# A change to a kernel

A Trainium2 kernel in raw Bass. Each change is traced through the code before it is run; then its result is given, and at the end why.

## The inputs

From the reference program:

~~~python
D_MODEL = 1024
BATCH = 1
SEQ = 1024
DEPTH = 1
DEC_BATCH = 1
DEC_SEQ = 32
PAST_LEN = 256
CHUNK = 64
Q_BLOCK = 128
N_HEADS = 8
QK_NOPE = 64
QK_ROPE = 32
V_HEAD = 64
KV_LORA = 256
Q_LORA = 768
D_ATTN = N_HEADS * V_HEAD
D_CONV = 512
CONV_W = 3
D_MIX = D_ATTN + D_CONV
D_IN_PROJ = Q_LORA + KV_LORA + QK_ROPE + 3 * D_CONV
D_FF = ((8 * D_MODEL + 3 * 256 - 1) // (3 * 256)) * 256
ROPE_THETA = 10000.0
EPS = 1e-6
SM_SCALE = (QK_NOPE + QK_ROPE) ** -0.5
kernel_name = "hybrid_mla_shortconv_streaming_step"
_drawn_inputs = setup_inputs
def setup_inputs(seed: int = 0) -> dict:
    key = jax.random.key(seed)
    ks = jax.random.split(key, 24)
    def nrm(k, shape, s):
        return jax.random.normal(k, shape, jnp.float32) * s
    return {
        "x_prompt": nrm(ks[0], (BATCH, SEQ, D_MODEL), 1.0),
        "x_sample": nrm(ks[1], (DEC_BATCH, DEC_SEQ, D_MODEL), 1.0),
        "c_prompt": nrm(ks[2], (BATCH, D_MODEL), 1.0),
        "c_sample": nrm(ks[3], (DEC_BATCH, D_MODEL), 1.0),
        "cache_kv_latent": nrm(ks[4], (DEPTH, DEC_BATCH, PAST_LEN, KV_LORA), 1.0),
        "cache_k_rope": nrm(ks[5], (DEPTH, DEC_BATCH, PAST_LEN, QK_ROPE), 1.0),
        "state_conv": nrm(ks[6], (DEPTH, DEC_BATCH, CONV_W - 1, D_CONV), 0.5),
        "w_ada": nrm(ks[7], (DEPTH, D_MODEL, 6 * D_MODEL), 0.5 * D_MODEL ** -0.5),
        "b_ada": nrm(ks[8], (DEPTH, 6 * D_MODEL), 0.02),
        "norm_mix_g": 1.0 + nrm(ks[9], (DEPTH, D_MODEL), 0.02),
        "w_in": nrm(ks[10], (DEPTH, D_MODEL, D_IN_PROJ), D_MODEL ** -0.5),
        "q_norm_g": 1.0 + nrm(ks[11], (DEPTH, Q_LORA), 0.02),
        "w_uq": nrm(ks[12], (DEPTH, Q_LORA, N_HEADS * (QK_NOPE + QK_ROPE)), Q_LORA ** -0.5),
        "kv_norm_g": 1.0 + nrm(ks[13], (DEPTH, KV_LORA), 0.02),
        "w_ukv": nrm(ks[14], (DEPTH, KV_LORA, N_HEADS * (QK_NOPE + V_HEAD)), KV_LORA ** -0.5),
        "conv_w": nrm(ks[15], (DEPTH, CONV_W, D_CONV), CONV_W ** -0.5),
        "conv_b": nrm(ks[16], (DEPTH, D_CONV), 0.02),
        "w_out": nrm(ks[17], (DEPTH, D_MIX, D_MODEL), D_MIX ** -0.5),
        "norm_ffn_g": 1.0 + nrm(ks[18], (DEPTH, D_MODEL), 0.02),
        "w_gate": nrm(ks[19], (DEPTH, D_MODEL, D_FF), D_MODEL ** -0.5),
        "w_up": nrm(ks[20], (DEPTH, D_MODEL, D_FF), D_MODEL ** -0.5),
        "w_down": nrm(ks[21], (DEPTH, D_FF, D_MODEL), D_FF ** -0.5),
        "final_norm_g": 1.0 + nrm(ks[22], (D_MODEL,), 0.02),
    }
def setup_inputs(seed=0):
    import zlib
    import numpy as np
    out = dict(_drawn_inputs(seed))
    spreads = {}
    factors = {'cache_kv_latent': 3.052,
     'cache_k_rope': 6.111,
     'state_conv': 3.357,
     'q_norm_g': 8.0,
     'w_uq': 2.837,
     'conv_b': 8.0,
     'norm_ffn_g': 8.0,
     'final_norm_g': 2.815}
    for name, (base, spread) in spreads.items():
        noise = np.random.default_rng([zlib.crc32(name.encode()), seed]).standard_normal(out[name].shape)
        drawn = base * np.exp(spread * noise) if base else spread * noise
        out[name] = __import__('jax').numpy.asarray(drawn.astype(out[name].dtype))
    for name, factor in factors.items():
        out[name] = (out[name] * factor).astype(out[name].dtype)
    return out
~~~

## The kernel

This version passes the check below. Parts that the changes do not touch are left out, as marked.

~~~python
from contextlib import ExitStack
import numpy as np
import concourse.bass as bass
from concourse import mybir
F32 = mybir.dt.float32
F32R = mybir.dt.float32r
ALU = mybir.AluOpType
ACT = mybir.ActivationFunctionType
AX_X = mybir.AxisListType.X
P = 128
D = 1024
KD = D // P
S = 1024
SD = 32
T = S + SD
# ... lines 16 to 19 left out
HEADS = 8
NOPE, ROPE, VH = 64, 32, 64
HALF = ROPE // 2
# ... lines 23 to 25 left out
NJ = DCONV // P
# ... lines 27 to 32 left out
SCALE = float(NOPE + ROPE) ** -0.5
# ... lines 34 to 40 left out
V_BADA, V_NMIX, V_QG, V_KVG, V_CW, V_CB, V_FFN, V_FIN, V_C, V_ST, V_END = (
    0, 48, 56, 62, 64, 76, 80, 88, 96, 112, 120)
SH1, SC1, G1, SH2, SC2, G2 = (8 * n for n in range(6))
# ... lines 44 to 49 left out
G_CONV = 1
# ... lines 51 to 57 left out
G_XB = G_NQ + 1
HT = T // 2
HQ = HT // 2
KH = KD // 2
# ... lines 62 to 65 left out
RING = 3
ENTRIES, PRODUCTS, KEPT_ACT, KEPT_DVE = 18, 22, 7, 15
# ... lines 68 to 79 left out
MAX_BANK = (6, 6, 6, 6, 6, 7, 7, 6, 7)
MAX_SLOTS = {(0, 0): (0,), (0, 1): (1,), (1, 0): (2,), (1, 1): (3,), (2, 0): (4, 5, 6), (2, 1): (7, 8)}
TURN_SLOT = (3, 0)
ROWS = (5, 6, 7, 8, 4, 3, 2, 1, 0)
LATE_SPLIT = 256
LATE_FINISH = (2, 4, 6, 8, 10, 12)
# ... lines 86 to 97 stand in the diff
    return [c == w and k in range(a, b) for w, a, b in ADA_LOADS].index(True)
def key_tile(v):
    return (v * P, P) if v < 10 else (S + PAST, SD)
def value_bank(v):
    return (v + NCH) % 6
def build(nc, x_prompt, x_sample, c_prompt, c_sample, cache_kv_latent, cache_k_rope, state_conv,
# ... lines 104 to 107 left out
    with ctx:
        U = T * 4
        start = nc.sbuf_base
        ctx.enter_context(nc.sbuf_tensor("arena", [P, ARENA // 4], F32))
        def at(name, shape, dt, off):
            size = 4 * int(np.prod(shape[1:]))
            assert off % 32 == 0 and off + size <= ARENA, (name, off, size)
            return nc.alloc_sbuf_tensor_at(name, shape, dt, offset=ARENA0 + off)
        ARENA0 = -(-start // 32) * 32
        X = at("X", [P, KD, T], F32, 0)
        RAW = at("RAW", [P, 2, KD * P], F32, 8 * U)
        WH = at("WH", [P, 2, KD * P], F32R, 8 * U + 8192)
        WL = at("WL", [P, 2, KD * P], F32R, 8 * U + 16384)
        o = 8 * U + 24576
        COS = at("COS", [P, T], F32, o)
        SIN = at("SIN", [P, T], F32, o + U)
        IDENT = at("IDENT", [P, P], F32, o + 2 * U)
        ONES = at("ONES", [P, P], F32, o + 2 * U + 512)
        VEC = at("VEC", [P, P], F32, o + 2 * U + 1024)
        CS = at("CS", [P, KD, 32], F32, 8 * U + 24576 + 4096)
        MOD = at("MOD", [P, 48, 2], F32, o + 2 * U + 1600)
        A1 = at("A1", [P, 2, KD], F32, o + 2 * U + 1984)
# ... lines 130 to 135 left out
        MS = at("MS", [P, UNITS + 7], F32, o + 2 * U + 2304)
        RT = at("RT", [P, UNITS + 7], F32, o + 2 * U + 2368)
        ZERO = RT[:, UNITS + 6:UNITS + 7]
        EPSC = RT[:, UNITS + 5:UNITS + 6]
        B = o + 2 * U + 2432
        HH = at("HH", [P, KD, T], F32R, B)
# ... lines 142 to 148 stand in the diff
        VR = at("VR", [P, P], F32, B + 24 * U + 36864)
        AROW = at("AROW", [P, 4 * P], F32, B + 65536)
        UU = at("UU", [P, T + 2], F32, B + 24 * U)
        CC = at("CC", [P, T], F32, B + 24 * U + 4256)
        BB = at("BB", [P, T], F32, B + 25 * U + 4256)
        GG = at("GG", [P, T + 4], F32, B + 26 * U + 4256)
        ADA = at("ADA", [P, 2, KD, 2 * P], F32, B + 28 * U + 4256)
        ACC = at("ACC", [P, 2, 2, 2 * P], F32, 8 * U + 24576)
        SEL = at("SEL", [P, 4, P], F32, B + 28 * U + 20640)
        MSUM = at("MSUM", [P, 16, 16], F32, ARENA - 1024)
        SEL2 = at("SEL2", [P, 2], F32, 8 * U + 24576 + 8192)
        FULL = [at(f"FULL{n}", [P, T], F32, B + 24 * U + (0, 4256)[n]) for n in range(2)]
# ... lines 161 to 181 left out
        WQRH = [at("WQRH0", [P, KQ, HEADS * HALF], F32R, 6 * U), at("WQRH1", [P, KQ, HEADS * HALF], F32R, B + 44032)]
        WQRL = [at("WQRL0", [P, KQ, HEADS * HALF], F32R, 6 * U + 3072),
                at("WQRL1", [P, KQ, HEADS * HALF], F32R, B + 44032 + 3072)]
        WQNH = at("WQNH", [P, NJ, KQ, 2 * NOPE], F32R, B + 44032 + 6144)
        WQNL = [at(f"WQNL{j}", [P, KQ, 2 * NOPE], F32R, (B + 27136, 6 * U)[j // 2] + 3072 * (j % 2)) for j in range(NJ)]
# ... lines 187 to 195 left out
        SUMS = [at("SUMS0", [P, T], F32, B + 12416), at("SUMS1", [P, T], F32, B + 24 * U)]
        PSM = at("PSM", [P, 2, 3 * SD], F32, B + 16640)
        o = B + 24 * U + 5248
        QF = at("QF", [P, T], F32, o)
# ... lines 200 to 230 left out
        EH = at("EH", [P, RING, KH * P], F32R, 8 * U + 12288)
        EL = at("EL", [P, RING, KH * P], F32R, 8 * U + 18432)
# ... lines 233 to 239 left out
        PS = ctx.enter_context(nc.psum_tensor("PS", [P, 8, 512], F32))
# ... lines 241 to 257 left out
        ada_row_full = sem("ada_row_full")
        ada_row_kept = sem("ada_row_kept")
        ada_turned = sem("ada_turned")
# ... lines 261 to 264 left out
        mod_kept = sem("mod_kept")
        scales_ready = sem("scales_ready")
        w_hi = sem("w_hi")
        w_lo = sem("w_lo")
# ... lines 269 to 273 left out
        h_scaled = sem("h_scaled")
        h_full_dve = sem("h_full_dve")
        h_full_act = sem("h_full_act")
        h_hi = sem("h_hi")
        h_lo = sem("h_lo")
# ... lines 279 to 366 left out
        ada0_loaded = [sem(f"ada0_loaded{n}") for n in range(len(ADA_LOADS))]
# ... lines 368 to 375 left out
        wada = w_ada[0].rearrange("(k p) m -> p k m", p=P)
# ... lines 377 to 445 left out
        def _(sp):
            sp.dma_start(IDENT[:], c_ident).then_inc(ident_loaded, 16)
            for n, (a, b) in enumerate(X_LOADS):
                c = min(b, KD)
                sp.dma_start(XR[:, a:c], x_prompt[0, a * P:c * P, :].rearrange("(u p) d -> p u d", p=P))\
                    .then_inc(x_loaded[n], 16)
# ... lines 452 to 461 stand in the diff
            sp.wait_ge(vec_full, 1)
            def load_ada(n, col):
                sp.dma_start(ADA[:, n % 2], wada[:, :, bass.ds(col, 2 * P)]).then_inc(ada_loaded[n % 2], 16)
            def load_slot(s, src, k=KD, dyn=0):
                sp.wait_ge(w_lo, 2 * dyn + (s + 1))
                sp.dma_start(raw(s, k), src).then_inc(raw_loaded[s % 2], 16)
# ... lines 468 to 480 left out
            sp.wait_ge(w_lo, S_KR + 1)
            for q, done in ((0, kr_half_loaded), (1, raw_loaded[S_KR % 2])):
                sp.dma_start(raw(S_KR)[:, :, 32 * q:32 * q + HALF],
                             win[:, :, C_KR + q * HALF:C_KR + (q + 1) * HALF]).then_inc(done, 16)
# ... lines 485 to 487 left out
            for n in range(KQ):
                load_slot(S_CQ + n, win[:, :, n * P:(n + 1) * P])
                if n == 0:
# ... lines 491 to 494 left out
                    sp.wait_ge(ada_turned, 6)
# ... lines 496 to 567 left out
            def load_half(s, src, k, freed, i=0):
                if freed:
                    sp.wait_ge(entry_lo, ENTRIES * i + freed)
                sp.dma_start(weight_half(s).rearrange("p (k m) -> p k m", k=k), src).then_inc(half_loaded[s % RING], 16)
# ... lines 572 to 590 left out
            for p, n in enumerate(ROWS):
                sp.wait_ge(rows_kept, UNITS + p + 1)
                dst = y_prompt[0, n * P:(n + 1) * P, :] if n < KD else y_sample[0]
                sp.dma_start(dst, ORW[0:P if n < KD else SD, p % 4]).then_inc(y_stored[p % 4], 16)
# ... lines 595 to 600 left out
        def _(pe):
# ... lines 602 to 614 left out
            def gather_sums(bank, first, end):
# ... lines 616 to 621 left out
                mm.then_inc(ada_turned, 1)
            def begin_slot(s, dyn=0):
                pe.wait_ge(w_lo, 2 * dyn + (s + 3))
            def begin_group(g, dyn=0):
                pe.wait_ge(ps_free[g % 2], dyn + (g // 2 + 1))
# ... lines 627 to 641 left out
            def cut(pair, first=0):
                return [{k: buf[:, first + k, :] for k in range(buf.shape[1] - first)} for buf in pair]
            def weights_of(s, k=KD, m=0):
                return [{n: w[:, n, m * P:(m + 1) * P] for n in range(k)} for w in hi_lo(s, k)]
            def total(g, ss, tiles_summed):
                pe.wait_ge(summed, tiles_summed)
                begin_group(g)
# ... lines 649 to 652 left out
            def token_totals(bank, col, ss, tiles_summed):
                pe.wait_ge(summed, tiles_summed)
                for n in range(UNITS):
                    r = P if n < KD else SD
                    mm = pe.matmul(PS[0:r, bank, col + n:col + n + 1], ss[:, n * P:n * P + r], ONES[:, 0:1],
                                   start=True, stop=True)
                mm.then_inc(totals_ready, 1)
            def spread(g, norm):
                pe.wait_ge(tok_rstd, norm)
                begin_group(g)
                for n in range(UNITS):
                    r = P if n < KD else SD
                    mm = pe.matmul(PS[:, NCH * (g % 2) + n // 4, (n % 4) * P:(n % 4) * P + r],
                                   RT[0:r, n:n + 1].broadcast_to([r, P]), IDENT[0:r, 0:r], start=True, stop=True)
                mm.then_inc(ps_full[g % 2], 1)
            def ada_row(c, q):
# ... lines 669 to 675 stand in the diff
            def turn_row(n, c):
                pe.wait_ge(ada_row_kept, n + 1)
                for m in range(4):
                    mm = pe.matmul(PS[:, 6, 2 * (4 * c + m):2 * (4 * c + m) + 2], AROW[:, m * P:(m + 1) * P], SEL2[:],
# ... lines 680 to 716 stand in the diff
                begin_group(G_CONV + n, 3 * i)
                product(G_CONV + n, weights_of(n), h, range(KD))
            for n in range(2, 6):
                conv_group(n)
            with pe.Fori(1, 2) as i:
                for n in range(6):
                    conv_group(n, i)
            y = cut((YH, YL))
            begin_slot(S_COUT)
            for m in range(2):
                begin_group(G_COUT + m)
# ... lines 728 to 735 left out
            for n in range(1, 4):
                begin_slot(S_COUT + n)
                for m in range(2):
                    g = G_COUT + 2 * n + m
                    begin_group(g)
                    product(g, weights_of(S_COUT + n, NJ, m), y, range(NJ))
            for n in range(KKV):
                begin_slot(S_CKV + n)
# ... lines 744 to 831 left out
            def score_maxima(h, slot):
                for n in MAX_SLOTS.get(slot, ()):
# ... lines 834 to 840 left out
                    if t < KD:
                        for c in range(0, P * (t + 1), 512):
                            w = min(512, P * (t + 1) - c)
                            bank = MAX_BANK[n] + c // 512
# ... lines 845 to 940 left out
            def ao_step(g, k, first, last):
                t, m = divmod(g, KD)
                wh, wl = (ao_weights(m, part)[:, k * P:(k + 1) * P] for part in range(2))
# ... lines 944 to 986 left out
            def block_step(s, e, operand, k, first, last, ends):
                wh, wl = EH[:, e % RING, k * P:(k + 1) * P], EL[:, e % RING, k * P:(k + 1) * P]
# ... lines 989 to 1058 left out
            def last_down():
                i = NG - 1
                done = KEPT_DVE * i + 4
                pe.wait_ge(a_split, 2 * i + 2)
                for m in range(KD):
                    if m % 2 == 0:
                        pe.wait_ge(entry_lo, ENTRIES * i + (9 + m // 2))
                    pe.wait_ge(kept_dve, done - 4 if m == 0 else done - 3 if m == 1 else done - 1 if m == 2 else done + m - 3)
# ... lines 1067 to 1079 left out
                for j in range(2 * KD):
                    last, m = divmod(j, KD)
                    lo, hi = ((LATE_SPLIT, HT), (0, LATE_SPLIT))[last]
                    pe.wait_ge(kept_dve, done + 5 + j // 2 if j < 4 else done + 5 + j)
# ... lines 1084 to 1092 left out
                    if m % 2 == 1 and j < 2 * KD - 1:
                        if m == 1:
                            pe.wait_ge(kept_dve, done + KD * (last + 1))
                        turn(j // 2)
                pe.wait_ge(kept_dve, done + 3 * KD)
                for u in range(7, UNITS):
                    turn(u)
            def first_step(n, b, k):
                t, q = divmod(n, 4)
                wh, wl = (w[:, k * P:(k + 1) * P] for w in first_entry(2 * q + b))
# ... lines 1103 to 1142 left out
        def _(act):
            def split_hi(s, g, dyn=0, dyn_g=0):
                wait_loaded(act, s, dyn)
                wait_filled(act, g, dyn_g)
                act.activation(WH[:, s % 2, :], RAW[:, s % 2, :], ACT.Copy).then_inc(w_hi, 1)
            act.dma_start(VR[V_BADA:V_NMIX, :], b_ada[0].rearrange("(j p) -> j p", p=P)).then_inc(vec_loaded, 16)
            for row, src in ((V_NMIX, norm_mix_g[0]), (V_QG, q_norm_g[0]), (V_KVG, kv_norm_g[0]),
                             (V_CB, conv_b[0]), (V_FFN, norm_ffn_g[0]), (V_FIN, final_norm_g),
                             (V_C, c_prompt[0]), (V_C + KD, c_sample[0])):
                n = src.shape[0] // P
                act.dma_start(VR[row:row + n, :], src.rearrange("(j p) -> j p", p=P)).then_inc(vec_loaded, 16)
# ... lines 1154 to 1156 left out
            for n in range(UNITS):
# ... lines 1158 to 1165 left out
                if n == 5:
                    act.wait_ge(vec_ready, 1)
                    act.activation(CS[:, :, 0:2].rearrange("p k s -> p s k"),
                                   VEC[:, V_C:V_C + 2 * KD].rearrange("p (s k) -> p s k", s=2), ACT.Silu)\
                        .then_inc(cond_ready, 1)
            act.wait_ge(tok_var, 1)
            act.activation(MS[:, 0:UNITS], MS[:, 0:UNITS], ACT.Sqrt).then_inc(tok_dev, 1)
            def keep_row(n, c):
                act.wait_ge(ada_row_full, n + 1)
# ... lines 1175 to 1199 stand in the diff
            def root(ss, g):
                wait_kept(act, g)
                act.activation(ss[:], ss[:], ACT.Sqrt).then_inc(dev_ready, 1)
            def keep(g, dst, dyn=0):
                wait_filled(act, g, dyn)
                act.activation(in_chunks(dst), chunks(g), ACT.Copy).then_inc(ps_free[g % 2], 1)
            def begin_sums(n, dyn=0):
                act.wait_ge(ada_loaded[n % 2], 8 * dyn + 16 * (n // 2 + 1))
                act.wait_ge(acc_summed, dyn + (n + 1))
                for st in range(2):
                    act.activation(ACC[:, n % 2, st, :], ADA[:, n % 2, 0, :], ACT.Identity, bias=ZERO,
                                   scale=CS[:, 0, st:st + 1]).then_inc(acc_begun, 1)
            begin_sums(0)
            with act.Fori(0, 2) as i:
                for n in range(6):
                    j, q = divmod(n, 3)
                    begin_sums(n + 1, 6 * i)
                    split_hi(n + 2, G_CONV + n, 3 * i, 3 * i)
                    act.wait_ge((y_full, y_lo, y_full)[q], 2 * i + (j + 1))
                    keep(G_CONV + n, (UU[:, 0:T], CC[:], BB[:])[q], 3 * i)
# ... lines 1220 to 1222 left out
            for n in range(KKV):
                if n == 1:
# ... lines 1225 to 1227 left out
                    act.activation(hi_lo(S_KR)[0][:, :, 0:KRW], raw(S_KR)[:, :, 0:KRW], ACT.Copy)\
                        .then_inc(w_hi, 1)
# ... lines 1230 to 1244 left out
            def keep_rows(u):
                r, dst, kdst = (slice(0, P), lat_p, kr_p) if u < KD else (slice(0, SD), lat_s, kr_s)
# ... lines 1247 to 1255 left out
                act.dma_start(dst[0, 0, t, :], LO[r, u % 2]).then_inc(rows_stored[u % 2], 16)
# ... lines 1257 to 1299 left out
            def exponentials(h, i):
# ... lines 1301 to 1309 left out
                if i < KD:
                    nq = S - P * i
                    act.activation(PP[:, n % 2, 0:nq], PS[:, b:b + 2, :].rearrange("p b q -> p (b q)")[:, 0:nq], ACT.Exp,
                                   scale=SCALE).then_inc(exp_done, 1)
# ... lines 1314 to 1317 left out
            def keep_output(h, part):
# ... lines 1319 to 1321 left out
                src = PS[:, (4, 5, 4)[part], 0:t.stop - t.start]
# ... lines 1323 to 1326 left out
                act.activation(SUMS[j % 2][rows, t], src[VH * (1 - e):VH * (2 - e), :], ACT.Copy).then_inc(o_kept, 1)
# ... lines 1328 to 1345 left out
            def square(t, m):
                act.wait_ge(ao_kept, KD * t + m + 1)
                if m == 0:
                    dst = SS3[t][:]
                else:
                    dst = SQ3[:, m % 2, :]
                    if m >= 3 or t == 1:
                        act.wait_ge(summed, 7 + 7 * t + max(0, m - 2))
                act.activation(dst, X[:, m, t * HT:(t + 1) * HT], ACT.Square).then_inc(squared, 1)
# ... lines 1355 to 1372 left out
            def round_block(e, src, i=0):
                if e >= RING:
                    act.wait_ge(product_full, PRODUCTS * i + used_after(e - RING))
                dst = EH[:, e % RING, :]
                act.activation(dst if len(src.shape) == 2 else dst.rearrange("p (k c) -> p k c", k=2), src, ACT.Copy)\
# ... lines 1378 to 1393 left out
                    round_weights(n, ORDER[n], e, s, c, i)
            def modulate(src, m, t):
                act.wait_ge(n2_scaled, KD * t + m + 1)
                for st, c in ((0, slice(0, HT)),) if t == 0 else ((0, slice(0, S - HT)), (1, slice(S - HT, HT))):
                    ins = act.activation(src[:, c], src[:, c], ACT.Identity,
                                         bias=MOD[:, SH2 + m, st:st + 1], scale=A2[:, st, m:m + 1])
# ... lines 1400 to 1406 stand in the diff
                    token_root_half(2)
                for q in ((), (0,), (1, 2), (3, 4), (5, 6), (7,), (), ())[m]:
                    src = (N11, N21)[q // KH][:, q % KH, :]
                    modulate(src, q, 0)
                    act.wait_ge(n2_full, q + 1)
                    round_operand(("B11", "B21")[q // KH], q % KH, src)
# ... lines 1413 to 1465 left out
            def keep_product(dst, s, full, i=0):
                act.wait_ge(product_full, PRODUCTS * i + full)
                act.activation(dst, slot(s), ACT.Copy).then_inc(kept_act, 1)
# ... lines 1469 to 1530 left out
        def _(dve):
            dve.sem_inc(w_lo, 2)
# ... lines 1533 to 1543 left out
            for n in range(UNITS):
# ... lines 1545 to 1549 left out
                if n == 2:
                    dve.wait_ge(vec_full, 1)
                    dve.tensor_copy(VEC[:, 0:V_END], PS[:, 7, 0:V_END]).then_inc(vec_ready, 1)
            def add_square(ss, sq, sums, done=0):
                dve.wait_ge(squared, sums)
                dve.wait_ge(summed, done)
                dve.tensor_tensor(ss[:], ss[:], sq, ALU.add).then_inc(summed, 1)
            dve.wait_ge(square_summed, UNITS)
            dve.tensor_scalar(MS[:, 0:UNITS], MS[:, 0:UNITS], 1.0 / D, EPS, ALU.mult, ALU.add).then_inc(tok_var, 1)
            dve.wait_ge(tok_dev, 1)
            dve.reciprocal(RT[:, 0:UNITS], MS[:, 0:UNITS]).then_inc(tok_rstd, 1)
            def token_rstd(norm):
                dve.wait_ge(totals_ready, norm - 1)
                dve.tensor_scalar(MS[:, 0:KD], PS[:, 7, 0:KD], 1.0 / D, EPS, ALU.mult, ALU.add)
                dve.tensor_scalar(MS[0:SD, KD:UNITS], PS[0:SD, 7, KD:UNITS], 1.0 / D, EPS, ALU.mult, ALU.add)\
                    .then_inc(tok_var, 1)
                dve.wait_ge(tok_dev, norm)
                dve.reciprocal(RT[:, 0:UNITS], MS[:, 0:UNITS]).then_inc(tok_rstd, 1)
            def variance(ss, g, width):
                wait_filled(dve, g)
                dve.tensor_scalar(in_chunks(ss[:]), chunks(g), 1.0 / width, EPS, ALU.mult, ALU.add)\
                    .then_inc(ps_free[g % 2], 1)
            def invert(ss, n):
# ... lines 1573 to 1584 stand in the diff
                    ins = dve.tensor_tensor(MOD[:, first:first + n, st].rearrange("p (c m) -> p c m", m=2), src[:, :, st, :],
                                            VEC[:, first:first + n].rearrange("p (c m) -> p c m", m=2), ALU.add)
                ins.then_inc(mod_kept, 1)
                dve.wait_ge(mod_kept, done)
            def scales(a, sc, gain):
                for st in range(2):
                    dve.scalar_tensor_tensor(a[:, st, :], MOD[:, sc:sc + KD, st], 1.0, VEC[:, gain:gain + KD],
                                             ALU.add, ALU.mult).then_inc(scales_ready, 1)
            dve.wait_ge(vec_ready, 1)
            def scale_tokens(k):
                dve.tensor_tensor(XN[:, k, :], X[:, k, :], PS[:, 0:NCH, :].rearrange("p n c -> p (n c)")[:, 0:T],
                                  ALU.mult).then_inc(h_scaled, 1)
            def split_lo(s, dyn=0):
                dve.wait_ge(w_hi, 2 * dyn + (s + 1))
                dve.tensor_tensor(WL[:, s % 2, :], RAW[:, s % 2, :], WH[:, s % 2, :].bitcast(F32), ALU.subtract)\
                    .then_inc(w_lo, 1)
            dve.wait_ge(cond_ready, 1)
            dve.wait_ge(ident_loaded, 16)
            dve.tensor_reduce(SEL2[:], IDENT[:].rearrange("p (j s) -> p s j", j=4)[:, 0:2, :], AX_X, ALU.add)\
# ... lines 1604 to 1620 stand in the diff
                        ins = dve.tensor_scalar(FULL[k % 2][:, t], XN[:, k, t], A1[:, st, k:k + 1],
                                                MOD[:, SH1 + k, st:st + 1], ALU.mult, ALU.add)
                    ins.then_inc(h_full_dve, 1)
                    dve.wait_ge(h_full_dve, len(set(range(k + 1)) - set(FULL_BY_ACT)))
                else:
                    dve.wait_ge(h_full_act, FULL_BY_ACT.index(k) + 1)
# ... lines 1627 to 1632 stand in the diff
                    for st in range(2):
                        if k == 1:
                            dve.wait_ge(acc_begun, 2 * dyn + (2 * n + st + 1))
                        else:
                            dve.wait_ge(acc_step, 12 * dyn + (12 * n + 2 * k - 3 + st))
                        dve.scalar_tensor_tensor(acc[:, st, :], ada[:, k, :], CS[:, k, st:st + 1], acc[:, st, :],
                                                 ALU.mult, ALU.add).then_inc(acc_step if k < KD - 1 else acc_ready, 1)
                if ks[-1] == KD - 1:
# ... lines 1641 to 1643 left out
                    dve.tensor_reduce(sums, acc.rearrange("p s (b i) -> p (s b) i", i=32), AX_X, ALU.add,
                                      apply_transpose=True).then_inc(acc_summed, 1)
            dve.memset(GG[:, 0:CW - 1], 0.0)
            def conv_half(i, first):
                for n in range(6):
                    if n == 0 and first:
                        accumulate(n, 0, range(0, KH))
                        split_lo(n + 2)
# ... lines 1652 to 1654 left out
                    if n % 3 < 2:
                        split_lo(n + 2, 3 * i)
# ... lines 1657 to 1663 left out
                    dve.tensor_copy(GG[:, S + 2:S + 4],
                                    VEC[:, V_ST:V_END].rearrange("p (r j) -> p r j", r=CW - 1)[:, :, bass.ds(j, 1)]
                                    .rearrange("p r a -> p (r a)"))
                    dve.tensor_tensor(GG[:, 2:S + 2], CC[:, 0:S], UU[:, 0:S], ALU.mult)
                    dve.tensor_tensor(GG[:, S + 4:], CC[:, S:T], UU[:, S:T], ALU.mult).then_inc(gated, 1)
# ... lines 1669 to 1671 left out
                    taps = [VEC[:, bass.ds(V_CW + NJ * w + j, 1)] for w in range(CW)]
                    dve.tensor_scalar(UU[:], GG[:, 0:T + 2], taps[0], VEC[:, bass.ds(V_CB + j, 1)],
                                      ALU.mult, ALU.add).then_inc(conv_step, 1)
                    for w in (1, 2):
                        dve.wait_ge(conv_step, 3 * j + w)
                        dve.scalar_tensor_tensor(UU[:], GG[:, w:T + 2 + w], taps[w], UU[:], ALU.mult, ALU.add)\
                            .then_inc(conv_step, 1)
                    split_lo(n + 2, 3 * i)
                    wait_kept(dve, g, 3 * i)
                    dve.wait_ge(conv_step, 3 * j + 3)
                    dve.tensor_tensor(CC[:, 0:S], BB[:, 0:S], UU[:, 0:S], ALU.mult)
                    dve.tensor_tensor(CC[:, S:T], BB[:, S:T], UU[:, S + 2:T + 2], ALU.mult).then_inc(y_full, 1)
                    dve.wait_ge(y_full, j + 2)
                    dve.tensor_copy(tile_of(YH, j), CC[:]).then_inc(y_hi, 1)
                    dve.wait_ge(y_hi, j + 1)
                    dve.tensor_tensor(tile_of(YL, j), CC[:], tile_of(YH, j).bitcast(F32), ALU.subtract)\
                        .then_inc(y_lo, 1)
            conv_half(0, True)
            with dve.Fori(1, 2) as i:
# ... lines 1691 to 1697 stand in the diff
                for src, t, st in streams(g):
                    dst = X[:, m, t] if isinstance(m, int) else X[:, bass.ds(m, 1), t].rearrange("p a t -> p (a t)")
                    if t.start == 0:
                        dst = dst.rearrange("p (n c) -> p n c", n=2)
                    scalar = MOD[:, gate + m, st:st + 1] if isinstance(m, int) else \
                        MOD[:, bass.ds(m + gate, 1), st:st + 1].rearrange("p a s -> p (a s)")
                    ins = dve.scalar_tensor_tensor(dst, src, scalar, dst, ALU.mult, ALU.add)
                ins.then_inc(ps_free[g % 2], 1)
            for n in range(4):
# ... lines 1707 to 1711 left out
                if n < 3:
                    split_lo(S_COUT + n + 2)
            dve.memset(KR[0:64, :], 0.0).then_inc(zeroed, 1)
            dve.memset(SSQ[:], 0.0).then_inc(zeroed, 1)
            split_lo(S_CKV + 1)
            dve.wait_ge(w_hi, S_KR + 1)
            kr = hi_lo(S_KR)[0]
            dve.tensor_tensor(kr[:, :, KRW:P], raw(S_KR)[:, :, 0:KRW], kr[:, :, 0:KRW].bitcast(F32), ALU.subtract)\
                .then_inc(w_lo, 1)
            split_lo(S_KR + 1)
# ... lines 1722 to 1728 stand in the diff
            dve.wait_ge(k_rope_part, 1)
            dve.tensor_tensor(in_chunks(CQ[0:KRW, KQ - 1, :]), in_chunks(CQ[0:KRW, KQ - 1, :]),
                              chunks(g, slice(0, KRW)), ALU.add).then_inc(ps_free[g % 2], 1)
            wait_kept(dve, g)
            lo, up = slice(0, HALF), slice(32, 32 + HALF)
            parts = ((slice(0, S), 0), (slice(S, T), PAST))
            for dst, wide, rows, src_rows, table in (
                    (KR, 1, lo, lo, COS), (TR, 0, lo, up, SIN), (KR, 1, up, lo, SIN), (TR, 0, up, up, COS)):
                for t, off in parts:
                    ins = dve.tensor_tensor(dst[rows, t.start + off * wide:t.stop + off * wide],
                                            CQ[src_rows, KQ - 1, t], table[src_rows, t], ALU.mult)
            ins.then_inc(k_rope_part, 1)
            dve.wait_ge(k_rope_part, 2)
            for rows, op in ((lo, ALU.subtract), (up, ALU.add)):
# ... lines 1743 to 1747 left out
            def rest_rotary(q):
                c = NOPE + q * HALF
                hi, lo = (w[q][:].rearrange("p k (h c) -> p k h c", h=HEADS) for w in (WQRH, WQRL))
                dve.wait_ge(wq_rotary, q + 1)
                dve.tensor_tensor(lo, wq[:, :, :, c:c + HALF], hi.bitcast(F32), ALU.subtract).then_inc(wq_rotary_lo, 1)
            def rest_query(j):
                hi, lo = (w.rearrange("p k (e c) -> p k e c", e=2) for w in (WQNH[:, j], WQNL[j][:]))
                dve.wait_ge(wqn_ready, j + 1)
                dve.tensor_tensor(lo, wq[:, :, 2 * j:2 * j + 2, 0:NOPE], hi.bitcast(F32), ALU.subtract).then_inc(wqn_lo, 1)
            for n in range(KQ):
# ... lines 1758 to 1761 left out
                if n == 1:
                    for f in range(KKV):
                        for t in (slice(0, S), slice(S, T)):
                            dve.scalar_tensor_tensor(CKV[:, f, t], CKV[:, f, t], VEC[:, V_KVG + f:V_KVG + f + 1],
                                                     SSK[:, t], ALU.mult, ALU.mult).then_inc(lat_ready, 1)
# ... lines 1767 to 1773 left out
                dve.tensor_tensor(CQL[:, n, :], CQ[:, n, :], CQH[:, n, :].bitcast(F32), ALU.subtract).then_inc(cq_lo, 1)
                dve.wait_ge(summed, n + 1)
                dve.tensor_tensor(SSQ[:], SSQ[:], SQ2[:], ALU.add).then_inc(summed, 1)
# ... lines 1777 to 1788 left out
            for buf in (QROT[:, 0, :], QROT[:, 1, :], SIN[:], COS[:]):
                dve.tensor_tensor(buf, buf, SSQ[:], ALU.mult).then_inc(q_rope_step, 1)
            wait_filled(dve, G_XB)
            dve.wait_ge(q_rope_step, 4)
            ins = dve.tensor_tensor(in_chunks(QF[:]), chunks(G_XB), in_chunks(SIN[:]), ALU.mult)
            ins.then_inc(q_part, 1)
            dve.wait_ge(q_part, 1)
            dve.tensor_tensor(QROT[:, 0, :], QROT[:, 0, :], QF[:], ALU.subtract).then_inc(q_rope_step, 1)
# ... lines 1797 to 1800 left out
            dve.tensor_tensor(QROT[:, 1, :], QROT[:, 1, :], QF[:], ALU.add).then_inc(q_rope_step, 1)
# ... lines 1802 to 1807 left out
            def rest_latents(count, t):
                dve.wait_ge(kv_hi, count)
                dve.tensor_tensor(LATL[:, :, t], LAT[:, :, t], LATH[:, :, t].bitcast(F32), ALU.subtract).then_inc(kv_lo, 1)
            for j in range(NJ):
# ... lines 1812 to 1815 left out
                if j == 0:
# ... lines 1817 to 1820 left out
                    dve.tensor_tensor(WKNL[:].rearrange("p k j (e c) -> p (k j e) c", e=2), wkv[:, :, 0:NOPE],
                                      hi.bitcast(F32), ALU.subtract).then_inc(kv_lo, 1)
                    hi = WVH[:].rearrange("p k (h c) -> p (k h) c", h=HEADS)
                    dve.wait_ge(kv_hi, 2)
                    dve.tensor_tensor(wkv_lo[:, :, NOPE:], wkv[:, :, NOPE:], hi.bitcast(F32), ALU.subtract).then_inc(kv_lo, 1)
# ... lines 1826 to 1837 left out
            def maxima(h, n):
# ... lines 1839 to 1843 left out
                first = 512 * (MAX_BANK[n] - 6) + (384 if t == 0 else 0)
                src = PS[0:nq, 6:8, :].rearrange("p b k -> p (b k)")[:, first:first + nk]
                dve.reduce_max(MX[0:nq, h % 2, t:t + 1], src, AX_X).then_inc(max_ready, 1)
# ... lines 1847 to 1862 left out
            def invert_sums(j):
                dve.wait_ge(o_kept, 6 * j + 6)
                for n in range(4):
                    c = slice(n * (T // 4), (n + 1) * (T // 4))
                    ins = dve.reciprocal(SUMS[j % 2][:, c], SUMS[j % 2][:, c])
# ... lines 1868 to 1900 left out
            def rest_ao(m):
                dve.wait_ge(aw_hi, m + 1)
                hi, lo = (ao_weights(m, part).rearrange("p (k c) -> p k c", k=NJ) for part in range(2))
                dve.tensor_tensor(lo, ao_block(m), hi.bitcast(F32), ALU.subtract).then_inc(aw_lo, 1)
            def invert_last_sums(t):
                dve.wait_ge(o_kept, 3 * HEADS - 1 + t)
                for n in range(2):
                    c = slice(t * HT + n * HQ, t * HT + (n + 1) * HQ)
                    ins = dve.reciprocal(SUMS[1][:, c], SUMS[1][:, c])
# ... lines 1910 to 1919 left out
            def add_half(t, m):
# ... lines 1921 to 1925 left out
                if t == 0:
                    dst = X[:, m, 0:HT].rearrange("p (n c) -> p n c", n=2)
                    ins = dve.scalar_tensor_tensor(dst, slot(s), MOD[:, G1 + m, 0:1], dst, ALU.mult, ALU.add)
                else:
                    for src, c, st in ((PS[:, 2 * s, 0:HQ], slice(HT, HT + HQ), 0),
                                       (PS[:, 2 * s + 1, 0:S - HT - HQ], slice(HT + HQ, S), 0),
                                       (PS[:, 2 * s + 1, S - HT - HQ:HQ], slice(S, T), 1)):
                        ins = dve.scalar_tensor_tensor(X[:, m, c], src, MOD[:, G1 + m, st:st + 1], X[:, m, c],
# ... lines 1934 to 1994 left out
            def scale_half(m, t):
                if m == 0:
                    dve.wait_ge(rstd_spread, t + 1)
                if t == 0:
                    dst = (N11, N21)[m // KH][:, m % KH, :]
                else:
                    dst = (N12, N22)[m // KH][:, m % KH, :]
                dve.tensor_tensor(dst, X[:, m, t * HT:(t + 1) * HT], rstd_row(), ALU.mult).then_inc(n2_scaled, 1)
            def rest_first(q):
                src = (N11, N21)[q // KH][:, q % KH, :]
# ... lines 2005 to 2059 left out
            def times_up(m, t, kept_d, gated, i=0):
                dve.wait_ge(silu_done, 3 * i + gated)
                dve.wait_ge(kept_dve, KEPT_DVE * i + kept_d)
                dve.tensor_tensor(part(SG, m, t), part(SG, m, t), part(UP, m, t), ALU.mult).then_inc(up_done, 1)
            def rest_gated_rows(m, done):
                dve.wait_ge(a_rounded, done + m + 1)
                dve.tensor_tensor(AL[:, m, :], SG[:, m, :], AH[:, m, :].bitcast(F32), ALU.subtract).then_inc(a_split, 1)
            def add_down(m, full, i=0):
                dve.wait_ge(product_full, PRODUCTS * i + full)
                b = 4 * (1 - m % 2)
                for src, t, st in ((PS[:, b:b + 3, 0:HQ], slice(0, 3 * HQ), 0),
                                   (PS[:, b + 3, 0:S - 3 * HQ], slice(3 * HQ, S), 0),
                                   (PS[:, b + 3, S - 3 * HQ:HQ], slice(S, T), 1)):
                    dst = X[:, m, t]
                    if t.start == 0:
                        dst = dst.rearrange("p (n c) -> p n c", n=3)
                    ins = dve.scalar_tensor_tensor(dst, src, MOD[:, G2 + m, st:st + 1], dst, ALU.mult, ALU.add)
                ins.then_inc(kept_dve, 1)
# ... lines 2078 to 2126 left out
            def up(last, i):
# ... lines 2128 to 2145 left out
                dve.tensor_tensor(part(SG, 1, 0), part(SG, 1, 0), slot(2), ALU.mult).then_inc(kept_dve, 1)
# ... lines 2147 to 2162 left out
            dve.tensor_tensor(E3L[:].rearrange("p (k c) -> p k c", k=2), down_block(3, 4),
                              E3H[:].rearrange("p (k c) -> p k c", k=2).bitcast(F32), ALU.subtract).then_inc(entry_lo, 1)
            def add_last(m):
                dve.wait_ge(product_full, PRODUCTS * (NG - 1) + 9 + m)
                s = (1, 0, 3, 2)[m % 4]
                for src, c, st in ((PS[:, 2 * s, 0:HQ], slice(HT, HT + HQ), 0),
                                   (PS[:, 2 * s + 1, 0:S - HT - HQ], slice(HT + HQ, S), 0),
                                   (PS[:, 2 * s + 1, S - HT - HQ:HQ], slice(S, T), 1)):
                    ins = dve.scalar_tensor_tensor(X[:, m, c], src, MOD[:, G2 + m, st:st + 1], X[:, m, c],
                                                   ALU.mult, ALU.add)
                ins.then_inc(kept_dve, 1)
            def add_late(j):
                last, m = divmod(j, KD)
                lo, hi = ((LATE_SPLIT, HT), (0, LATE_SPLIT))[last]
                dve.wait_ge(product_full, PRODUCTS * (NG - 1) + 9 + KD + j)
                dve.scalar_tensor_tensor(X[:, m, lo:hi], PS[:, LATE_BANKS[j % 4], 0:hi - lo], MOD[:, G2 + m, 0:1],
                                         X[:, m, lo:hi], ALU.mult, ALU.add).then_inc(kept_dve, 1)
            def finish_rows(u):
# ... lines 2181 to 2186 left out
                dve.scalar_tensor_tensor(ORW[0:r, u % 4, :], turned(u), RT[0:r, u:u + 1], GF[0:r], ALU.mult, ALU.mult)\
# ... lines 2188 to 2190 left out
            dve.wait_ge(tables_loaded, 48)
            for j in range(2 * KD):
                add_late(j)
                if j in LATE_FINISH:
                    finish_rows(LATE_FINISH.index(j))
            for u in range(len(LATE_FINISH), UNITS):
# ... lines 2197 to 2202 stand in the diff
            for a in range(4):
                rows = slice(32 * a, 32 * a + 32)
                for c in range(4):
                    ins = pool.tensor_copy(SEL[rows, c, 32 * c:32 * c + 32], IDENT[rows, rows])
            ins.then_inc(key_ends_set, 1)
            pool.wait_ge(wq_scaled, KQ)
# ... lines 2209 to 2288 left out
~~~

## The check

Each version is built for the chip and then run in the instruction-level simulator with its race detector on. The run must end, and the outputs must be finite and agree with the reference within bounds. A version can fail by a data race, a semaphore race, a deadlock, NaN or inf, wrong values, a read of memory that it has not written, or a refusal by the build. The simulator fills memory that was never written with NaN and refuses most reads of bytes that still belong to an earlier tile. The race detector takes semaphore waits and drains, with what follows from them, as order. Queue order serves between TensorE's matmuls and transposes, except in the row-tile case below; on another engine it does not order a compute instruction's write after an earlier compute instruction's read, whatever the distance. It also counts as data races, when nothing orders them, two engines on one PSUM bank and 32-partition quadrant, reads included; two matmuls from different row tiles of one tiling mode into one bank and quadrant; and two Pool instructions in which different Q7 cores both read or both write the same 16 partitions, the cores being counted from each operand's start partition. A wait on an engine's compute instruction covers its earlier compute instructions. Most reads of SBUF or PSUM bytes last written under another tensor's name are refused, padding included.

## Change 1, to the kernel above

~~~diff
--- before.py
+++ after.py
@@ -86,12 +86,12 @@
 LATE_BANKS = (2, 3, 0, 1)
 Q_GROUP = (0, 1, 0, 0)
 K_GROUP = (1, 1, 0, 1)
-FULL_BY_ACT = (3, 6)
+FULL_BY_ACT = (1, 3, 6)
 SQUARES = KKV + KQ + 2 * KD
 X_LOADS = ((0, 1), (1, 3), (3, 5), (5, 7), (7, 9))
-ADA_LOADS = ((0, 0, 4), (0, 4, 8), (1, 0, 4), (1, 4, 8), (2, 0, 8), (3, 0, 4), (3, 4, 8))
+ADA_LOADS = ((0, 0, 4), (0, 4, 8), (2, 0, 4), (2, 4, 8), (1, 0, 8), (3, 0, 4), (3, 4, 8))
 LATE = 3
-ADA_BANK = (4, 5, 7, 3)
+ADA_BANK = (4, 7, 5, 7)
 def x_load(u):
     return [u in range(*r) for r in X_LOADS].index(True)
 def ada_load(c, k):
@@ -142,7 +142,7 @@
         HL = at("HL", [P, KD, T], F32R, B + 8 * U)
         YH = at("YH", [P, NJ, T], F32R, B + 16 * U)
         YL = at("YL", [P, NJ, T], F32R, B + 20 * U)
-        ADA0 = at("ADA0", [P, KD, 16 * P], F32, B)
+        ADA0 = [at(f"ADA0_{c}", [P, KD, 4 * P], F32, B + (0, 4 * U, 8 * U, 12 * U)[c]) for c in range(4)]
         XN = at("XN", [P, KD, T], F32, B + 16 * U)
         XJ = at("XJ", [P, D], F32, B + 16 * U)
         XR = at("XR", [P, UNITS, D], F32, B + 24 * U)
@@ -452,10 +452,10 @@
                 if b > KD:
                     sp.dma_start(XR[0:SD, KD], x_sample[0]).then_inc(x_loaded[n], 16)
             for n, (c, a, b) in enumerate(ADA_LOADS):
-                if (c, a) == (3, 0):
+                if (c, a) == (1, 0):
                     for s, col in ((0, C_U), (1, C_GC)):
                         sp.dma_start(raw(s), win[:, :, col:col + P]).then_inc(raw_loaded[s], 16)
-                sp.dma_start(ADA0[:, a:b, c * 4 * P:(c + 1) * 4 * P], wada[:, a:b, c * 4 * P:(c + 1) * 4 * P])\
+                sp.dma_start(ADA0[c][:, a:b], wada[:, a:b, c * 4 * P:(c + 1) * 4 * P])\
                     .then_inc(ada0_loaded[n], 16)
             sp.wait_ge(x_turned, UNITS)
             sp.wait_ge(square_summed, UNITS)
@@ -669,7 +669,7 @@
                 pe.wait_ge(ada0_loaded[ada_load(c, q * KH)], 16)
                 for k in range(q * KH, (q + 1) * KH):
                     j = k % 4
-                    mm = pe.matmul(PS[32 * j:32 * (j + 1), ADA_BANK[c], :], CS[:, k, :], ADA0[:, k, c * 4 * P:(c + 1) * 4 * P],
+                    mm = pe.matmul(PS[32 * j:32 * (j + 1), ADA_BANK[c], :], CS[:, k, :], ADA0[c][:, k, :],
                                    start=(k < 4), stop=(k >= 4))
                 if q == 1:
                     mm.then_inc(ada_row_full, 1)
@@ -680,37 +680,63 @@
                                    start=True, stop=True)
                 mm.then_inc(ada_turned, 1)
             pe.wait_ge(cond_ready, 1)
+            ada_row(0, 0)
             pe.wait_ge(x_kept_dve, UNITS)
             spread(G_N1, 1)
-            ada_row(0, 0)
             ada_row(0, 1)
             pe.wait_ge(sel_ready, 1)
-            for c in range(1, 4):
-                ada_row(c, 0)
-                turn_row(c - 1, c - 1)
-                ada_row(c, 1)
-            turn_row(3, 3)
+            ada_row(2, 0)
+            turn_row(0, 0)
+            ada_row(2, 1)
+            turn_row(1, 2)
             h = cut((HH, HL))
-            begin_slot(0)
-            begin_slot(1)
             begin_group(G_CONV)
-            begin_group(G_CONV + 1)
-            def front_step(n, k):
+            def front_part(n, k, lo):
                 b = NCH * ((G_CONV + n) % 2)
                 wh, wl = weights_of(n)
-                pe.wait_ge(h_hi, k + 1)
-                for q, (w, x) in enumerate(((wh, HH), (wl, HH), (wh, HL))):
-                    if q == 2:
-                        pe.wait_ge(h_lo, k + 1)
+                if lo:
+                    pe.wait_ge(h_lo, k + 1)
+                else:
+                    pe.wait_ge(h_hi, k + 1)
+                for q, (w, x) in (((2, (wh, HL)),) if lo else ((0, (wh, HH)), (1, (wl, HH)))):
+                    if q == 0 and k == 0:
+                        pe.wait_ge(w_hi, n + 1)
+                    if q == 1 and k == 0:
+                        pe.wait_ge(w_lo, n + 3)
                     for c in range(NCH):
                         mm = pe.matmul(PS[:, b + c, 0:CH], w[k], x[:, k, c * CH:(c + 1) * CH],
                                        start=(k == 0 and q == 0), stop=(k == KD - 1 and q == 2))
-                if k == KD - 1:
+                if k == KD - 1 and lo:
                     mm.then_inc(ps_full[(G_CONV + n) % 2], 1)
-            for k in range(KD + LATE):
+            def front_step(n, k):
+                front_part(n, k, False)
+                front_part(n, k, True)
+            for k in range(KH):
+                front_part(0, k, False)
+            ada_row(1, 0)
+            ada_row(1, 1)
+            front_part(0, 0, True)
+            begin_group(G_CONV + 1)
+            front_part(1, 0, False)
+            front_part(0, 1, True)
+            front_part(1, 1, False)
+            turn_row(2, 1)
+            front_part(1, 2, False)
+            front_part(0, 2, True)
+            front_part(1, 3, False)
+            pe.wait_ge(ada_row_kept, 3)
+            ada_row(3, 0)
+            front_part(0, 3, True)
+            front_part(1, 0, True)
+            ada_row(3, 1)
+            front_part(1, 1, True)
+            front_part(1, 2, True)
+            turn_row(3, 3)
+            front_part(1, 3, True)
+            for k in range(KH, KD + LATE):
                 if k < KD:
                     front_step(0, k)
-                if k >= LATE:
+                if k >= KH + LATE:
                     front_step(1, k - LATE)
             def conv_group(n, i=0):
                 begin_slot(n, 3 * i)
@@ -1175,25 +1201,37 @@
                 if n >= 1:
                     act.wait_ge(ada_turned, n)
                 act.activation(AROW[:], PS[:, ADA_BANK[c], :], ACT.Copy).then_inc(ada_row_kept, 1)
-            for c in range(3):
-                keep_row(c, c)
-            for n in range(2):
+            def round_slot(n):
                 wait_loaded(act, n)
                 act.activation(WH[:, n, :], RAW[:, n, :], ACT.Copy).then_inc(w_hi, 1)
+            def scale_tile(dst, k):
+                for st, t in ((0, slice(0, S)), (1, slice(S, T))):
+                    ins = act.activation(dst[:, t], XN[:, k, t], ACT.Identity,
+                                         bias=MOD[:, SH1 + k, st:st + 1], scale=A1[:, st, k:k + 1])
+                return ins
+            def scale_hi(k):
+                act.wait_ge(h_scaled, k + 1)
+                scale_tile(HH[:, k, :], k).then_inc(h_hi, 1)
+            def scale_full(k):
+                if k >= 2:
+                    act.wait_ge(h_lo, k - 1)
+                scale_tile(FULL[k % 2], k).then_inc(h_full_act, 1)
+            keep_row(0, 0)
+            keep_row(1, 2)
+            round_slot(0)
+            act.wait_ge(scales_ready, 2)
+            for k in range(KH):
+                scale_hi(k)
+            round_slot(1)
+            scale_full(1)
+            keep_row(2, 1)
+            scale_full(3)
             keep_row(3, 3)
-            act.wait_ge(scales_ready, 2)
-            for k in range(KD):
-                act.wait_ge(h_scaled, k + 1)
-                for st, t in ((0, slice(0, S)), (1, slice(S, T))):
-                    ins = act.activation(HH[:, k, t], XN[:, k, t], ACT.Identity,
-                                         bias=MOD[:, SH1 + k, st:st + 1], scale=A1[:, st, k:k + 1])
-                ins.then_inc(h_hi, 1)
+            act.wait_ge(scales_ready, 4)
+            for k in range(KH, KD):
+                scale_hi(k)
                 if k in FULL_BY_ACT:
-                    act.wait_ge(h_lo, k - 1)
-                    for st, t in ((0, slice(0, S)), (1, slice(S, T))):
-                        ins = act.activation(FULL[k % 2][:, t], XN[:, k, t], ACT.Identity,
-                                             bias=MOD[:, SH1 + k, st:st + 1], scale=A1[:, st, k:k + 1])
-                    ins.then_inc(h_full_act, 1)
+                    scale_full(k)
             def token_root(norm):
                 act.wait_ge(tok_var, norm)
                 act.activation(MS[:, 0:UNITS], MS[:, 0:UNITS], ACT.Sqrt).then_inc(tok_dev, 1)
@@ -1400,7 +1438,7 @@
                 ins.then_inc(n2_full, 1)
             def round_operand(name, k, src):
                 act.activation(HBH[name][:, k, :], src, ACT.Copy).then_inc(operand_hi, 1)
-            act.wait_ge(scales_ready, 4)
+            act.wait_ge(scales_ready, 6)
             for m in range(KD):
                 square(1, m)
                 if m == 0:
@@ -1573,12 +1611,21 @@
                 dve.wait_ge(dev_ready, n + 1)
                 dve.reciprocal(ss[:], ss[:]).then_inc(rstd_ready, 1)
                 dve.wait_ge(rstd_ready, n + 1)
-            def add_bias(bank, first, n, done):
-                src = PS[:, bank, 0:2 * n].rearrange("p (m s) -> p m s", s=2)
+            def add_row_bias(c):
+                src = PS[:, 6, 8 * c:8 * c + 8].rearrange("p (m s) -> p m s", s=2)
                 for st in range(2):
-                    ins = dve.tensor_tensor(MOD[:, first:first + n, st], src[:, :, st], VEC[:, first:first + n], ALU.add)
+                    ins = dve.tensor_tensor(MOD[:, 4 * c:4 * c + 4, st], src[:, :, st], VEC[:, 4 * c:4 * c + 4], ALU.add)
                 ins.then_inc(mod_kept, 1)
-                dve.wait_ge(mod_kept, done)
+            def first_scales(q):
+                add_row_bias(q)
+                add_row_bias(q + 2)
+                dve.wait_ge(mod_kept, 2 * q + 2)
+                ks = slice(KH * q, KH * (q + 1))
+                for st in range(2):
+                    dve.scalar_tensor_tensor(A1[:, st, ks], MOD[:, SC1 + KH * q:SC1 + KH * (q + 1), st], 1.0,
+                                             VEC[:, V_NMIX + KH * q:V_NMIX + KH * (q + 1)], ALU.add, ALU.mult)\
+                        .then_inc(scales_ready, 1)
+                dve.wait_ge(scales_ready, 2 * q + 2)
             def add_late_bias(bank, first, n, done):
                 src = PS[:, bank, 0:2 * n].rearrange("p (c s m) -> p c s m", s=2, m=2)
                 for st in range(2):
@@ -1604,17 +1651,18 @@
                 .then_inc(sel_ready, 1)
             wait_filled(dve, G_N1)
             dve.wait_ge(x_kept_dve, UNITS)
-            for k in range(KD):
+            for k in range(KH + 1):
+                scale_tokens(k)
+            dve.wait_ge(ada_turned, 2)
+            first_scales(0)
+            for k in range(KH + 1, KD):
                 scale_tokens(k)
             dve.wait_ge(h_scaled, KD)
             dve.sem_inc(ps_free[G_N1 % 2], 1)
-            split_lo(0)
-            split_lo(1)
-            dve.wait_ge(ada_turned, 4)
-            add_bias(6, 0, 16, 1)
-            scales(A1, SC1, V_NMIX)
-            dve.wait_ge(scales_ready, 2)
             for k in range(KD):
+                if k == KH:
+                    dve.wait_ge(ada_turned, 4)
+                    first_scales(1)
                 if k not in FULL_BY_ACT:
                     dve.wait_ge(h_lo, max(k - 1, 0))
                     for st, t in ((0, slice(0, S)), (1, slice(S, T))):
@@ -1627,6 +1675,7 @@
                 dve.wait_ge(h_hi, k + 1)
                 dve.tensor_tensor(HL[:, k, :], FULL[k % 2][:], HH[:, k, :].bitcast(F32), ALU.subtract).then_inc(h_lo, 1)
             dve.wait_ge(h_lo, KD)
+            dve.wait_ge(w_lo, 4)
             def accumulate(n, dyn=0, ks=range(KD)):
                 acc, ada = ACC[:, n % 2], ADA[:, n % 2]
                 for k in ks[1:] if ks[0] == 0 else ks:
@@ -1691,7 +1740,7 @@
                 conv_half(i, False)
             accumulate(0, 12, range(0, KH))
             dve.wait_ge(ada_turned, 5)
-            add_late_bias(7, 16, 24, 2)
+            add_late_bias(7, 16, 24, 5)
             scales(A2, SC2, V_FFN)
             def add_gated(g, gate, m, dyn_g=0):
                 wait_filled(dve, g, dyn_g)
@@ -1722,7 +1771,7 @@
             dve.wait_ge(squared, 2)
             dve.tensor_tensor(SSK[:], SSK[:], SQ2[:], ALU.add).then_inc(summed, 1)
             dve.wait_ge(ada_turned, 6)
-            add_late_bias(6, 40, 8, 3)
+            add_late_bias(6, 40, 8, 6)
             g = G_KR
             dve.wait_ge(tables_loaded, 32)
             dve.wait_ge(zeroed, 2)
@@ -2197,6 +2246,9 @@
                 finish_rows(u)
         @block.gpsimd
         def _(pool):
+            for n in range(2):
+                pool.wait_ge(w_hi, n + 1)
+                pool.tensor_tensor(WL[:, n, :], RAW[:, n, :], WH[:, n, :].bitcast(F32), ALU.subtract).then_inc(w_lo, 1)
             pool.memset(SEL[:], 0.0).then_inc(key_ends_set, 1)
             pool.wait_ge(ident_loaded, 16)
             pool.wait_ge(key_ends_set, 1)
~~~

### Trace

1. Inventory, in diff order.
   - Constants: `FULL_BY_ACT` gains 1; `ADA_LOADS` takes row 2 before row 1; `ADA_BANK` becomes (4, 7, 5, 7).
   - Arena: `ADA0` splits into four tensors at B + (0, 4U, 8U, 12U).
   - SP: the row DMAs write `ADA0[c][:, a:b]`, and the raw slots 0 and 1 go before row 1.
   - PE: `ada_row` reads `ADA0[c][:, k, :]`. Rows, turns and first conv groups interleave through `front_part`, on banks 0 to 7, with waits on `w_hi`, `w_lo`, `h_hi`, `h_lo`, `ada_row_kept`.
   - ACT: `keep_row`, `round_slot`, `scale_hi`, `scale_full` reordered; the later `scales_ready` wait becomes 6.
   - DVE: `add_row_bias` and `first_scales` in two halves; `split_lo(0)` and `split_lo(1)` go; a wait on `w_lo` 4 comes; late bias counts 5 and 6.
   - Pool: two `tensor_tensor` writes of `WL` with `w_lo` increments.

2. Slot splits on Pool. Are the operands legal, and does `w_lo` keep its meaning? `WL`, `RAW`, `WH` are SBUF, all from partition 0, so each Q7 core keeps its own 16 partitions. DVE's `sem_inc(w_lo, 2)` comes first on its queue; Pool's first increment follows `w_hi` 1, which follows `ada_row_full`, `cond_ready` and `vec_ready` from DVE. Value 3 is thus the initial 2 plus Pool's first, and 4 is both. `load_slot` of slot 2 waits 3, of slot 3 waits 4. DVE's wait on 4 comes before its later splits. Ordered.

3. PSUM banks. Groups 1 and 2 use banks 3 to 5 and 0 to 2. Row 0 is in bank 4, row 2 in bank 5. `turn_row(0, 0)` waits `ada_row_kept` 1 and `turn_row(1, 2)` waits 2, both before `front_part(0, 0, False)` writes banks 3 to 5. Rows 1 and 3 share bank 7; `pe.wait_ge(ada_row_kept, 3)` stands before `ada_row(3, 0)`, so ACT has read row 1. Bank 7 also held the vectors, and PE's `cond_ready` follows the `VEC` copy. These reuses close.

4. Scale counts. `first_scales(0)` needs two turned rows, 0 and 2: shifts 0 to 3 are MOD columns 0 to 3 from c = 0, scales SC1 = 8 to 11 from c = 2. `mod_kept` goes 1, 2, then 3, 4. `scales_ready` goes 2, 4, and the late `scales` gives 6. The late bias waits of 5 and 6 agree.

5. Is there a cycle among `h_lo`, `h_full_act` and the rows? ACT does `scale_hi(0..3)`, `round_slot(1)`, `scale_full(1)` with no `h_lo` wait, then `keep_row(2, 1)`. DVE k=0 fills `FULL[0]` and needs `h_hi` 1; k=1 needs `h_full_act` 1 and `h_hi` 2. `scale_full(3)` waits `h_lo` 2, which DVE reaches through `h_full_act` 1 and `h_hi` 2. PE issues `ada_row(1, 0)` and `ada_row(1, 1)` before its first `h_lo` wait. `keep_row(3, 3)` needs row 3, issued after waits up to `h_lo` 4, which DVE reaches through `h_full_act` 2. No cycle shows.

6. Space of the new row tensors. U = 1056 * 4 = 4224 bytes; each `ADA0_c` holds 8 * 512 * 4 = 16384 bytes. Relative to B:
   - ADA0_0: 0 to 16384.
   - ADA0_1: 16896 to 33280.
   - ADA0_2: 33792 to 50176.
   - ADA0_3: 50688 to 67072.
   - `XN` starts at 16U = 67584, clear of all four.
   - `AROW = at("AROW", [P, 4 * P], F32, B + 65536)` is outside the diff: 65536 to 67584.

   The old tensor ended at 8 * 2048 * 4 = 65536, exactly where `AROW` begins. The new gaps of 512 bytes between rows push ADA0_3 past it. Its k=7 slab runs 50688 + 7 * 2048 = 65024 to 67072, so its last 1536 bytes are the first 1536 bytes of `AROW`, on all partitions.

7. Does anything order the two users of 65536 to 67072? One writer is the DMA for `ADA_LOADS` entry (3, 4, 8), n = 6, into `ADA0[3][:, 4:8]`. SP's printed loop issues all seven loads with no wait between them, and `sp.wait_ge(x_turned, UNITS)` comes afterwards. The other writer is ACT: `act.activation(AROW[:], PS[:, ADA_BANK[c], :], ACT.Copy)`, first for c = 0 in `keep_row(0, 0)`.
   That one waits `ada_row_full` 1. PE raises it after `ada0_loaded[0]` and `ada0_loaded[1]`, the two halves of row 0. Neither says anything of load 6. The Trainium skill's DMA page says that DMAs sharing an engine or queue are not ordered by it, and only the completion semaphore gives order. `ada0_loaded[6]` is first waited on by PE in `ada_row(3, 1)`, after `keep_row(2, 1)` is already done.
   The ACT writes of rows 0, 2 and 1 are therefore unordered against that DMA. PE's `AROW` reads in `turn_row(0, 0)`, `turn_row(1, 2)` and `turn_row(2, 1)` also have no order against it.

8. What follows in the data? If the DMA lands last, a turned row may read weight bytes where `AROW` should stand, or bytes written under the other name. If an ACT write lands last, `ada_row(3, 1)` reads `ADA0[3][:, 7, :]` with 384 of its 512 columns replaced by row results. Either is a fault, and both rest on the shared bytes of step 6; the unordered pair of step 7 leaves open which write lands last.

9. Do the other overlays hold? `HH` 0 to 3 covers B to B + 4U, over ADA0_0, and ACT writes it after `ada_row_full` 1. `HH` 4 to 7 covers ADA0_1; `scale_hi(4)` follows `keep_row(2, 1)`, hence row 1's matmuls. `HL` 0 to 3 covers ADA0_2, written by DVE after `ada_turned` 2, which follows row 2 on PE. `HL` 4 to 7 covers ADA0_3 and `AROW`, and DVE waits `ada_turned` 4 before k = 4. Only the ADA0_3 with `AROW` pair is open.

10. Weighing. The semaphore counts, bank reuse and queue interleaving come out consistent. The address overlap of 1536 bytes exists on every schedule, with a DMA write and an ACT write that nothing orders, starting at the first `keep_row`. Wrong values or a refused read by name would come after it, depending on timing. The forecast is a data race.

Verdict before the run: it fails with a data race (chance of passing: 3 in 100).

### Result

The version failed with a data race.

~~~text
RaceCondition: Single-core race (core 0)
WRITE(AROW_81) without proper synchronization with prior op WRITE(ADA0_3_76) that updates ada0_loaded6 to 16, but this WRITE only waited on ada0_loaded6 >= 0. The prior op is SDMA packets on HWDGE queue of SP (qSPDynamicHW) engines 0,1,2,3,4,5,6,7,8,9,10,11,12,13,14,15 (#15 on engine 0).
Prior Instruction I-221 :  SP DMACopy out=[dt.float32@ADA0_3_76_set+2048:[[4096, 128], [512, 4], [1, 512]]] in=[dt.float32@in_w_ada_set+3147264:[[6144, 128], [786432, 4], [1, 512]]] queue=qSPDynamicHW mode=Copy oob_is_err=True cce_op=AluOpType.bypass single_packet=False ant_dge_precooked=True  update:S[ada0_loaded6]+=16
Current Instruction I-5896 : ACT Activation wait:S[ada_row_full]>=1 out=[dt.float32@AROW_81_set:[[512, 128], [1, 512]]] in=[dt.float32@PS_set+2048:[[4096, 128], [1, 512]], 0, 1, 0] func=ActivationFunctionType.Copy  update:S[ada_row_kept]++1
~~~

## Trying a fix

Steps 6 and 7 found it: `AROW_81` is the row buffer at B + 65536, `ADA0_3_76` the tensor ending at B + 67072, and the write waits only on `ada_row_full`, never `ada0_loaded6`. `AROW` needs other bytes: closing the gaps would let `HH` 3 overwrite row 1.

~~~diff
--- before.py
+++ after.py
@@ -148,5 +148,5 @@
         XR = at("XR", [P, UNITS, D], F32, B + 24 * U)
         VR = at("VR", [P, P], F32, B + 24 * U + 36864)
-        AROW = at("AROW", [P, 4 * P], F32, B + 65536)
+        AROW = at("AROW", [P, 4 * P], F32, B + 25 * U + 4256)
         UU = at("UU", [P, T + 2], F32, B + 24 * U)
         CC = at("CC", [P, T], F32, B + 24 * U + 4256)
~~~

`AROW` now takes the first 2048 bytes of `BB`, inside `XR` and clear of `FULL` and `ADA`. `tok_var` and `ada_row_full` follow the reads of `XR`; the later `BB` write waits for a conv group that PE issues after `turn_row(3, 3)`. `BB` is then written whole. The risk is a left-out early tensor on these bytes, or a second fault later in the interleaving. The counts traced so far hold, so passing is likelier. Chance of passing: 77 in 100.

The patched version passed the check.

The pass confirms the move: no byte of `AROW` is shared with `ADA0_3` any more, so the patch cures the fault without a new wait and gives up no part of the change. That every reader of `XR` is done before the first `AROW` write rests partly on left-out lines, where the forecast states it as fact; the checker reported no race there. The patched version was not run on a chip.

## Why change 1 failed

Two writes to the same bytes need an order between them; the checker's message applies that rule. Before the change the two tensors only touched, with no shared byte, so no wait between the load and ACT's copy was needed.

A chip would be exposed too: a late DMA could spoil a kept row, and an early one could lose part of the k = 7 weights. Neither outcome was run.

The trace in hindsight. The forecast was right. Steps 6 and 7 decided it, the first by adding up the bytes, the second by finding no wait between the two writers. The recount agrees: 67072 - 65536 = 1536 bytes, or 384 of 512 columns.

The orders that steps 2 to 5 and 9 closed also stand in the patched version, which differs from the failing one only in the place of `AROW`. Step 3 did not examine `ada_row(0, 0)` moving above `pe.wait_ge(x_kept_dve, UNITS)`. The earlier PE lines that would show any use of bank 4 are left out, and the pass settles that doubt for the checker only. The effects in step 8 were not run.

To carry over. When a tensor at a fixed arena offset is moved, resized or split, recompute the byte range of each part against every tensor that it may now meet. Where two ranges share bytes, look for an order between each write of one and every access of the other; where the earlier access is a DMA, a wait on its completion semaphore gives that order.
